# # Rescheduling of the expert gathers against the gate scatters, with new positions for the next layer's modulation dots

A Trainium2 kernel in raw Bass, reviewed for correctness before it was run.

## The reference

~~~python
import math
import jax
import jax.numpy as jnp
from jax import lax
import numpy as np
D_MODEL = 1024
BATCH = 1
SEQ = 128
DEPTH = 2
DEC_BATCH = 1
DEC_SEQ = 512
PAST_LEN = 128
GRID_W = 64
EPS = 1e-6
MIX_WIDTH = D_MODEL
POOL_WIDTH = D_MODEL // 4
POOL_GROUPS = 4
POOL_GROUP_DIM = POOL_WIDTH // POOL_GROUPS
POOL_WINDOWS = (2, 4, 8, 16)
GLA_HEADS = 4
GLA_DV = 64
GLA_DK = 32
GLA_WIDTH = GLA_HEADS * GLA_DV
GLA_GATE_RANK = 16
GLA_GATE_TAU = 16.0
GLA_CHUNK = 64
ATTN_HEADS = 8
ATTN_KV_HEADS = 2
ATTN_GROUP = ATTN_HEADS // ATTN_KV_HEADS
HEAD_DIM = 64
ATTN_WIDTH = ATTN_HEADS * HEAD_DIM
WINDOW = 128
ATTN_BLOCK = 128
ROPE_THETA = 10000.0
NEG_INF = -1e30
PEER_HEADS = 8
PEER_N_KEYS = 128
PEER_N_EXPERTS = PEER_N_KEYS * PEER_N_KEYS
PEER_QUERY_DIM = 128
PEER_TOPK = 16
PEER_TOKEN_BLOCK = 128
IN_SIZES = (POOL_WIDTH, GLA_HEADS * GLA_DK, GLA_HEADS * GLA_DK, GLA_WIDTH, GLA_WIDTH, GLA_GATE_RANK, GLA_GATE_RANK, ATTN_HEADS * HEAD_DIM, ATTN_KV_HEADS * HEAD_DIM, ATTN_KV_HEADS * HEAD_DIM)
IN_WIDTH = 1824
kernel_name = 'hybrid_pool_gla_swa_peer_dit_step'
def _rmsnorm(x, g):
    xf = x.astype(jnp.float32)
    y = xf * lax.rsqrt(jnp.mean(xf * xf, axis=-1, keepdims=True) + EPS)
    return (y * g.astype(jnp.float32)).astype(x.dtype)
def _split_proj(p):
    cuts = np.cumsum(IN_SIZES)[:-1].tolist()
    return jnp.split(p, cuts, axis=-1)
def _pool_mix(x, w, scale):
    B, T, _ = x.shape
    xg = x.reshape(B, T, POOL_GROUPS, POOL_GROUP_DIM)
    cs = jnp.concatenate([jnp.zeros((B, 1, POOL_GROUPS, POOL_GROUP_DIM), jnp.float32),
                          jnp.cumsum(xg.astype(jnp.float32), axis=1)], axis=1)
    t = jnp.arange(T)
    diffs = []
    for g, win in enumerate(POOL_WINDOWS):
        left = win // 2
        right = win - 1 - left
        lo = jnp.maximum(t - left, 0)
        hi = jnp.minimum(t + right + 1, T)
        csg = cs[:, :, g]
        mean = (csg[:, hi] - csg[:, lo]) / (hi - lo).astype(jnp.float32)[None, :, None]
        diffs.append(mean.astype(x.dtype) - xg[:, :, g])
    d = jnp.stack(diffs, axis=2)
    y = jnp.einsum('btgc,gcd->btgd', d, w)
    return y.reshape(B, T, POOL_WIDTH) * scale
def _gla_log_decay(z, w2, b2):
    B, T, _ = z.shape
    logit = (z @ w2 + b2).astype(jnp.float32)
    return (jax.nn.log_sigmoid(logit) / GLA_GATE_TAU).reshape(B, T, GLA_HEADS, GLA_DK)
def _gla_scan(q, k, v, log_a, s0):
    B, T, H, dk = q.shape
    dv = v.shape[-1]
    C = GLA_CHUNK
    nc = T // C
    def chunks(a):
        return a.astype(jnp.float32).reshape(B, nc, C, H, a.shape[-1]).transpose(1, 0, 3, 2, 4)
    qc, kc, vc, ac = chunks(q), chunks(k), chunks(v), chunks(log_a)
    causal = jnp.tril(jnp.ones((C, C), dtype=bool))[:, :, None]
    def step(S, inp):
        qb, kb, vb, ab = inp
        b = jnp.cumsum(ab, axis=2)
        inter = jnp.einsum('bhtd,bhde->bhte', qb * jnp.exp(b), S)
        diff = b[:, :, :, None, :] - b[:, :, None, :, :]
        decay = jnp.where(causal, jnp.exp(jnp.where(causal, diff, 0.0)), 0.0)
        scores = jnp.einsum('bhtd,bhsd,bhtsd->bhts', qb, kb, decay)
        intra = jnp.einsum('bhts,bhse->bhte', scores, vb)
        b_last = b[:, :, -1:, :]
        S_new = jnp.exp(b_last[:, :, 0, :])[..., None] * S + jnp.einsum('bhsd,bhse->bhde', kb * jnp.exp(b_last - b), vb)
        return S_new, inter + intra
    S, o = lax.scan(step, s0.astype(jnp.float32), (qc, kc, vc, ac))
    o = o.transpose(1, 0, 3, 2, 4).reshape(B, T, H, dv)
    return o.astype(v.dtype), S.astype(s0.dtype)
def _gla_bidir(q, k, v, la_f, la_b, s0_f, s0_b):
    o_f, s_f = _gla_scan(q, k, v, la_f, s0_f)
    rev = lambda a: jnp.flip(a, axis=1)
    o_b, s_b = _gla_scan(rev(q), rev(k), rev(v), rev(la_b), s0_b)
    return o_f + rev(o_b), s_f, s_b
def _gla_output(o, g, norm_g):
    B, T, H, dv = o.shape
    of = o.astype(jnp.float32)
    of = of * lax.rsqrt(jnp.mean(of * of, axis=-1, keepdims=True) + EPS)
    of = of * norm_g.reshape(H, dv).astype(jnp.float32)
    return of.reshape(B, T, H * dv).astype(o.dtype) * jax.nn.silu(g)
def _axial_rope(x, pos_row, pos_col):
    half = HEAD_DIM // 2
    nf = half // 2
    freqs = ROPE_THETA ** (-jnp.arange(nf, dtype=jnp.float32) / nf)
    def rot(xa, pos):
        ang = pos.astype(jnp.float32)[:, None] * freqs[None, :]
        cos = jnp.cos(ang)[None, :, None, :]
        sin = jnp.sin(ang)[None, :, None, :]
        x1, x2 = xa[..., :nf], xa[..., nf:]
        return jnp.concatenate([x1 * cos - x2 * sin, x1 * sin + x2 * cos], axis=-1)
    xf = x.astype(jnp.float32)
    return jnp.concatenate([rot(xf[..., :half], pos_row), rot(xf[..., half:], pos_col)], axis=-1).astype(x.dtype)
def _context_attention(q, k, v, sink):
    B, T, _, _ = q.shape
    nqb = T // ATTN_BLOCK
    scale = HEAD_DIM ** -0.5
    qb = q.reshape(B, nqb, ATTN_BLOCK, ATTN_KV_HEADS, ATTN_GROUP, HEAD_DIM).transpose(1, 0, 2, 3, 4, 5)
    sink_b = sink.reshape(ATTN_KV_HEADS, ATTN_GROUP).astype(jnp.float32)
    def one(qblk):
        s = jnp.einsum('bqgrd,bkgd->bgrqk', qblk, k).astype(jnp.float32) * scale
        sk = jnp.broadcast_to(sink_b[None, :, :, None, None], s.shape[:-1] + (1,))
        p = jax.nn.softmax(jnp.concatenate([s, sk], axis=-1), axis=-1)[..., :-1]
        return jnp.einsum('bgrqk,bkgd->bqgrd', p.astype(v.dtype), v)
    o = lax.map(one, qb)
    return o.transpose(1, 0, 2, 3, 4, 5).reshape(B, T, ATTN_WIDTH)
def _latent_attention(q, k, v, ck, cv, sink):
    B, T, _, _ = q.shape
    nb = T // ATTN_BLOCK
    scale = HEAD_DIM ** -0.5
    qb = q.reshape(B, nb, ATTN_BLOCK, ATTN_KV_HEADS, ATTN_GROUP, HEAD_DIM)
    pad = jnp.zeros((B, ATTN_BLOCK, ATTN_KV_HEADS, HEAD_DIM), k.dtype)
    def band(a):
        ap = jnp.concatenate([pad, a, pad], axis=1).reshape(B, nb + 2, ATTN_BLOCK, ATTN_KV_HEADS, HEAD_DIM)
        return jnp.concatenate([ap[:, :-2], ap[:, 1:-1], ap[:, 2:]], axis=2)
    kw, vw = band(k), band(v)
    blk = jnp.arange(nb)
    qpos = blk[:, None] * ATTN_BLOCK + jnp.arange(ATTN_BLOCK)[None, :]
    kpos = (blk[:, None] - 1) * ATTN_BLOCK + jnp.arange(3 * ATTN_BLOCK)[None, :]
    mask = ((jnp.abs(qpos[:, :, None] - kpos[:, None, :]) <= WINDOW)
            & (kpos >= 0)[:, None, :] & (kpos < T)[:, None, :])
    s_loc = jnp.einsum('bnqgrd,bnkgd->bngrqk', qb, kw).astype(jnp.float32) * scale
    s_loc = jnp.where(mask[None, :, None, None], s_loc, NEG_INF)
    s_ctx = jnp.einsum('bnqgrd,bkgd->bngrqk', qb, ck).astype(jnp.float32) * scale
    s_sink = jnp.broadcast_to(sink.reshape(ATTN_KV_HEADS, ATTN_GROUP).astype(jnp.float32)[None, None, :, :, None, None],
                              s_loc.shape[:-1] + (1,))
    p = jax.nn.softmax(jnp.concatenate([s_loc, s_ctx, s_sink], axis=-1), axis=-1)
    L = 3 * ATTN_BLOCK
    Lc = ck.shape[1]
    out = (jnp.einsum('bngrqk,bnkgd->bnqgrd', p[..., :L].astype(v.dtype), vw)
           + jnp.einsum('bngrqk,bkgd->bnqgrd', p[..., L:L + Lc].astype(v.dtype), cv))
    return out.reshape(B, T, ATTN_WIDTH)
def _peer(h, wq, subkeys, u, v):
    B, T, D = h.shape
    n = B * T
    hf = h.reshape(n, D)
    q = (hf @ wq).reshape(n, PEER_HEADS, 2, PEER_QUERY_DIM // 2)
    s = jnp.einsum('nhpd,hpkd->nhpk', q, subkeys).astype(jnp.float32)
    sv, si = lax.top_k(s, PEER_TOPK)
    cand = (sv[:, :, 0, :, None] + sv[:, :, 1, None, :]).reshape(n, PEER_HEADS, PEER_TOPK * PEER_TOPK)
    cand_idx = (si[:, :, 0, :, None] * PEER_N_KEYS + si[:, :, 1, None, :]).reshape(n, PEER_HEADS, PEER_TOPK * PEER_TOPK)
    top_v, top_pos = lax.top_k(cand, PEER_TOPK)
    experts = jnp.take_along_axis(cand_idx, top_pos, axis=-1)
    gates = jax.nn.softmax(top_v, axis=-1).astype(h.dtype)
    nblk = n // PEER_TOKEN_BLOCK
    xs = (hf.reshape(nblk, PEER_TOKEN_BLOCK, D),
          experts.reshape(nblk, PEER_TOKEN_BLOCK, PEER_HEADS * PEER_TOPK),
          gates.reshape(nblk, PEER_TOKEN_BLOCK, PEER_HEADS * PEER_TOPK))
    def blk_fn(args):
        xb, eb, gb = args
        act = jax.nn.gelu(jnp.einsum('td,tkd->tk', xb, u[eb]), approximate=False)
        return jnp.einsum('tk,tkd->td', gb * act, v[eb])
    y = lax.map(blk_fn, xs)
    return y.reshape(B, T, D)
def _trunk_layer(x, cvec, lp, ctx, pos):
    (w_ada, b_ada, n1, n2, w_in, pool_w, pool_scale, gla_w_f, gla_b_f, gla_w_b, gla_b_b,
     gla_norm, sink, w_out, peer_wq, peer_subkeys, peer_u, peer_v) = lp
    B, T, _ = x.shape
    sh1, sc1, gt1, sh2, sc2, gt2 = jnp.split(jax.nn.silu(cvec) @ w_ada + b_ada, 6, axis=-1)
    h = _rmsnorm(x, n1) * (1 + sc1) + sh1
    p_pool, gq, gk, gv, gg, gz_f, gz_b, aq, ak, av = _split_proj(h @ w_in)
    y_pool = _pool_mix(p_pool, pool_w, pool_scale)
    gq = gq.reshape(B, T, GLA_HEADS, GLA_DK) * GLA_DK ** -0.5
    gk = gk.reshape(B, T, GLA_HEADS, GLA_DK)
    gv = gv.reshape(B, T, GLA_HEADS, GLA_DV)
    la_f = _gla_log_decay(gz_f, gla_w_f, gla_b_f)
    la_b = _gla_log_decay(gz_b, gla_w_b, gla_b_b)
    aq = aq.reshape(B, T, ATTN_HEADS, HEAD_DIM)
    ak = ak.reshape(B, T, ATTN_KV_HEADS, HEAD_DIM)
    av = av.reshape(B, T, ATTN_KV_HEADS, HEAD_DIM)
    if ctx is None:
        s0 = jnp.zeros((B, GLA_HEADS, GLA_DK, GLA_DV), x.dtype)
        o, s_f, s_b = _gla_bidir(gq, gk, gv, la_f, la_b, s0, s0)
        y_attn = _context_attention(aq, ak, av, sink)
    else:
        ck, cv, s0_f, s0_b = ctx
        o, s_f, s_b = _gla_bidir(gq, gk, gv, la_f, la_b, s0_f, s0_b)
        pos_row, pos_col = pos
        aq = _axial_rope(aq, pos_row, pos_col)
        ak = _axial_rope(ak, pos_row, pos_col)
        y_attn = _latent_attention(aq, ak, av, ck, cv, sink)
    y_gla = _gla_output(o, gg, gla_norm)
    mix = jnp.concatenate([y_pool, y_gla, y_attn], axis=-1)
    x = x + gt1 * (mix @ w_out)
    h2 = _rmsnorm(x, n2) * (1 + sc2) + sh2
    x = x + gt2 * _peer(h2, peer_wq, peer_subkeys, peer_u, peer_v)
    return x, ak, av, s_f, s_b
def setup_inputs(seed: int = 0) -> dict:
    key = jax.random.key(seed)
    ks = jax.random.split(key, 27)
    D = D_MODEL
    def nrm(k, shape, s):
        return s * jax.random.normal(k, shape, jnp.float32)
    return {
        'x_prompt': nrm(ks[0], (BATCH, SEQ, D), 1.0),
        'x_sample': nrm(ks[1], (DEC_BATCH, DEC_SEQ, D), 1.0),
        'cache_k': nrm(ks[2], (DEC_BATCH, DEPTH, PAST_LEN, ATTN_KV_HEADS, HEAD_DIM), 1.0),
        'cache_v': nrm(ks[3], (DEC_BATCH, DEPTH, PAST_LEN, ATTN_KV_HEADS, HEAD_DIM), 1.0),
        'state_fwd': nrm(ks[4], (DEC_BATCH, DEPTH, GLA_HEADS, GLA_DK, GLA_DV), 0.5),
        'state_bwd': nrm(ks[5], (DEC_BATCH, DEPTH, GLA_HEADS, GLA_DK, GLA_DV), 0.5),
        'c': nrm(ks[6], (DEC_BATCH, D), 1.0),
        'c_ctx': nrm(ks[7], (D,), 1.0),
        'w_ada': nrm(ks[8], (DEPTH, D, 6 * D), 0.5 * D ** -0.5),
        'b_ada': nrm(ks[9], (DEPTH, 6 * D), 0.01),
        'norm1_g': 1.0 + nrm(ks[10], (DEPTH, D), 0.02),
        'norm2_g': 1.0 + nrm(ks[11], (DEPTH, D), 0.02),
        'w_in': nrm(ks[12], (DEPTH, D, IN_WIDTH), D ** -0.5),
        'pool_w': nrm(ks[13], (DEPTH, POOL_GROUPS, POOL_GROUP_DIM, POOL_GROUP_DIM), POOL_GROUP_DIM ** -0.5),
        'pool_scale': 1.0 + nrm(ks[14], (DEPTH, POOL_WIDTH), 0.1),
        'gla_gate_w_f': nrm(ks[15], (DEPTH, GLA_GATE_RANK, GLA_HEADS * GLA_DK), GLA_GATE_RANK ** -0.5),
        'gla_gate_b_f': nrm(ks[16], (DEPTH, GLA_HEADS * GLA_DK), 0.01),
        'gla_gate_w_b': nrm(ks[17], (DEPTH, GLA_GATE_RANK, GLA_HEADS * GLA_DK), GLA_GATE_RANK ** -0.5),
        'gla_gate_b_b': nrm(ks[18], (DEPTH, GLA_HEADS * GLA_DK), 0.01),
        'gla_norm_g': 1.0 + nrm(ks[19], (DEPTH, GLA_WIDTH), 0.02),
        'attn_sink': nrm(ks[20], (DEPTH, ATTN_HEADS), 0.5),
        'w_out': nrm(ks[21], (DEPTH, MIX_WIDTH, D), MIX_WIDTH ** -0.5),
        'peer_wq': nrm(ks[22], (DEPTH, D, PEER_HEADS * PEER_QUERY_DIM), D ** -0.5),
        'peer_subkeys': nrm(ks[23], (DEPTH, PEER_HEADS, 2, PEER_N_KEYS, PEER_QUERY_DIM // 2), (PEER_QUERY_DIM // 2) ** -0.5),
        'peer_u': nrm(ks[24], (DEPTH, PEER_N_EXPERTS, D), D ** -0.5),
        'peer_v': nrm(ks[25], (DEPTH, PEER_N_EXPERTS, D), D ** -0.5),
        'final_norm_g': 1.0 + nrm(ks[26], (D,), 0.02),
    }
def reference(x_prompt, x_sample, cache_k, cache_v, state_fwd, state_bwd, c, c_ctx,
              w_ada, b_ada, norm1_g, norm2_g, w_in, pool_w, pool_scale,
              gla_gate_w_f, gla_gate_b_f, gla_gate_w_b, gla_gate_b_b, gla_norm_g,
              attn_sink, w_out, peer_wq, peer_subkeys, peer_u, peer_v, final_norm_g):
    layer_params = (w_ada, b_ada, norm1_g, norm2_g, w_in, pool_w, pool_scale,
                    gla_gate_w_f, gla_gate_b_f, gla_gate_w_b, gla_gate_b_b, gla_norm_g,
                    attn_sink, w_out, peer_wq, peer_subkeys, peer_u, peer_v)
    xc = x_prompt
    c_ctx_b = c_ctx[None, None, :]
    ks_l, vs_l, sf_l, sb_l = [], [], [], []
    for l in range(DEPTH):
        lp = tuple(p[l] for p in layer_params)
        xc, k_l, v_l, s_f, s_b = _trunk_layer(xc, c_ctx_b, lp, None, None)
        ks_l.append(k_l)
        vs_l.append(v_l)
        sf_l.append(s_f)
        sb_l.append(s_b)
    y_prompt = _rmsnorm(xc, final_norm_g)
    new_cache_k = jnp.stack(ks_l, axis=1)
    new_cache_v = jnp.stack(vs_l, axis=1)
    new_state_fwd = jnp.stack(sf_l, axis=1)
    new_state_bwd = jnp.stack(sb_l, axis=1)
    n_lat = x_sample.shape[1]
    rows = n_lat // GRID_W
    pos = (jnp.repeat(jnp.arange(rows), GRID_W), jnp.tile(jnp.arange(GRID_W), rows))
    xs = x_sample
    c_b = c[:, None, :]
    for l in range(DEPTH):
        lp = tuple(p[l] for p in layer_params)
        ctx = (cache_k[:, l], cache_v[:, l], state_fwd[:, l], state_bwd[:, l])
        xs, _, _, _, _ = _trunk_layer(xs, c_b, lp, ctx, pos)
    y_sample = _rmsnorm(xs, final_norm_g)
    return (y_prompt, y_sample, new_cache_k, new_cache_v, new_state_fwd, new_state_bwd)
_drawn_inputs = setup_inputs
def setup_inputs(seed=0):
    import zlib
    import numpy as np
    out = dict(_drawn_inputs(seed))
    spreads = {}
    factors = {'cache_k': 4.115,
     'cache_v': 3.453,
     'state_fwd': 8.0,
     'state_bwd': 8.0,
     'norm2_g': 8.0,
     'pool_scale': 3.285,
     'gla_gate_b_f': 8.0,
     'gla_gate_b_b': 8.0,
     'gla_norm_g': 8.0,
     'attn_sink': 8.0,
     'peer_wq': 8.0,
     'peer_subkeys': 8.0,
     'peer_u': 8.0,
     'peer_v': 8.0,
     'final_norm_g': 2.788}
    for name, (base, spread) in spreads.items():
        noise = np.random.default_rng([zlib.crc32(name.encode()), seed]).standard_normal(out[name].shape)
        drawn = base * np.exp(spread * noise) if base else spread * noise
        out[name] = jnp.asarray(drawn.astype(out[name].dtype))
    for name, factor in factors.items():
        out[name] = (out[name] * factor).astype(out[name].dtype)
    return out
~~~

## The kernel before

This version passed the check below.

Parts that the change does not touch are left out, as marked.

~~~python
import numpy as np
import concourse.bass as bass
from concourse import mybir
F32 = mybir.dt.float32
BF16 = mybir.dt.bfloat16
U32 = mybir.dt.uint32
ALU = mybir.AluOpType
ACT = mybir.ActivationFunctionType
AX = mybir.AxisListType.X
P = 128
D = 1024
DEPTH = 2
KT = D // P
NB = 5
T = NB * P
TL = T - P
SEGS = ((0, P), (P, TL))
IN_W = 1824
HEADS, KVH, HD = 8, 2, 64
GH, GDK, GDV = 4, 32, 64
EPS = 1e-6
GRID_W = 64
NKEY = 128
TOPK = 16
PH = 8
SLOTS = PH * TOPK
N_EXP = NKEY * NKEY
GB = (0, 1)
DB = (2, 3, 4)
ORDER = DB + GB
NG = len(GB) * P
ND = len(DB) * P
JBLK = NKEY
UR, AR, VR, WR, GR = 4, 5, 4, 10, 5
ZERO_JS = 64
ZERO_DMAS = JBLK // ZERO_JS * 3
ADA_RING = 5
NMOD = 6 * KT
PAIRS = ((0, 1, 16), (1, 1, 8), (2, 1, 5), (3, 1, 4), (4, 1, 3), (5, 3, 2), (8, 8, 1))
NCAND = sum(n * m for _, n, m in PAIRS)
ROW_LEN = [m for _, n, m in PAIRS for _ in range(n)]
ROW_FROM = [sum(ROW_LEN[:r]) for r in range(TOPK)]
SHIFT = 10
NEG = -3.0e38
A_W, B_W = 768, 1056
PAD = 8
PADW = T + 4 * PAD
PSEG = (PAD, 3 * PAD + P)
def build(nc, a, out, depth=DEPTH):
    sems = []
    def sem(name):
        s = nc.alloc_semaphore(name)
        sems.append(s)
        return s
    def sb(name, width, dt=F32):
        return nc.alloc_sbuf_tensor(name, [P, width], dt)
# ... lines 57 to 61 left out
    arena = sb("arena", 16 * D)
    modT = sb("modT", DEPTH * 2 * NMOD)
    acols = sb("acols", DEPTH * (NMOD + 2 * KT))
    ident = sb("ident", P)
    identb = sb("identb", P, BF16)
# ... lines 67 to 80 left out
    ps = nc.alloc_psum_tensor("ps", [P, 8, 512], F32)
    modrow_d = nc.dram_tensor("modrow_d", (DEPTH, 2 * NMOD, P), F32, kind="Internal").ap()
    silu_d = nc.dram_tensor("silu_d", (1, 2 * D), F32, kind="Internal").ap()
    xs_d = nc.dram_tensor("xs_d", (NB, P, D), F32, kind="Internal").ap()
    gate_d = [nc.dram_tensor(f"gate_d{q}", (JBLK, P, ND), F32, kind="Internal").ap() for q in range(depth)]
    act_d = nc.dram_tensor("act_d", (JBLK, P, ND), F32, kind="Internal").ap()
# ... lines 87 to 95 left out
    hT = colsT[:, :].rearrange("p (k t) -> p k t", k=KT)
    mTs = [region(modT, q * 2 * NMOD, 2, 6, KT) for q in range(DEPTH)]
    b_cols = [region(acols, q * (NMOD + 2 * KT), 6, KT) for q in range(DEPTH)]
    n_cols = [region(acols, q * (NMOD + 2 * KT) + NMOD, 2, KT) for q in range(DEPTH)]
    mb = modbc[:, :].rearrange("p (v m d) -> p v m d", v=2, m=4)
    G1, SH2, A2, G2 = range(4)
# ... lines 102 to 166 left out
    pair_landed = [nc.alloc_semaphore(f"pair_landed{r}") for r in range(9)]
    g_sent = nc.alloc_semaphore("g_sent")
# ... lines 169 to 204 left out
    FIRST_MOD = 2 * KT
    def ada_col(lay, v, n):
        return modT[:, (lay * 2 + v) * NMOD + n:(lay * 2 + v) * NMOD + n + 1]
    def ada_dots(dve, c, lay, n, tile, silu_rows, junk):
        c.wait()
# ... lines 210 to 225 left out
    FIRST_TILES = [m * KT + k for k in range(KT) for m in range(2)]
# ... lines 227 to 307 left out
    for l in range(depth):
        mT = mTs[l]
        UNITS = ("ak", "aq0", "aq1", "swk", "aq2", "sw0", "aq3", "sw1", "av", "sw2", "sw3", "kc",
                 "gz", "gq", "log0", "gk", "log1", "p0", "p1", "gv0", "gv1", "gv2", "gv3", "gv4", "mod", "conv0", "conv1",
                 "gt0", "gt1")
        EARLY_UNITS = UNITS.index("kc") + 1
        BY_ACT = {n: 0 if n[:2] in ("sw", "kc", "lo", "mo") else 2 if n[:2] == "gv" else 1 for n in UNITS}
        BY_DVE = {n: 0 if n[:2] == "gv" else 2 if n[:2] == "lo" else 1 for n in UNITS}
        AT = {n: i for i, n in enumerate(UNITS)}
        ACT_AT = {n: sum(BY_ACT[m] for m in UNITS[:i + 1]) for i, n in enumerate(UNITS)}
        DVE_AT = {n: sum(BY_DVE[m] for m in UNITS[:i + 1]) for i, n in enumerate(UNITS)}
# ... lines 319 to 324 left out
        ZERO_STEP = 8
        PB = (1, 2, 3, 4, 0)
        NPAIR = 4 * NB
        pairs_ = [(p // NB, PB[p % NB]) for p in range(NPAIR)]
        PSTEPS = NPAIR + 3
        CACHE = -1
# ... lines 331 to 359 left out
        NP_ = len(prob)
        S = region(rows, 0, 10, 256)
# ... lines 362 to 369 left out
        ADA_STEP = (2, 3, 3, 3, 2, 1, 2, 2)
        ADA_EARLY = NMOD - FIRST_MOD - sum(ADA_STEP)
# ... lines 372 to 388 left out
        with nc.Block() as block:
            @block.sync
            def _(sp):
# ... lines 392 to 424 left out
                if l == 0:
                    for i in range(2, sum(ADA_STEP)):
                        load_ada2(i)
                    sp.wait_ge(ada_used, NMOD - FIRST_MOD)
                for dst, src in ((pw, a["pool_w"][l]), (S[:, 1], a["sf"][l]), (S[:, 8], a["sb"][l])):
                    sp.dma_start(dst, src).then_inc(st_landed, 16)
# ... lines 431 to 436 left out
                sp.wait_ge(u_dve, DVE_AT["mod"])
                sp.dma_start(modrow_d[l], modt[0:2 * NMOD]).then_inc(stored, 16)
                sp.wait_ge(S_ready, len(ups))
                for h in range(GH):
# ... lines 441 to 490 left out
            def _(pe):
# ... lines 492 to 538 left out
                def turn_mod():
                    free("mod")
                    pe.wait_ge(mod_ready, 1)
                    pe.transpose(ps[0:2 * NMOD, 6, 0:P], modT[:, l * 2 * NMOD:(l + 1) * 2 * NMOD], ident[:, :]).then_inc(u_mm, 1)
                def turn_gla(n):
                    t = int(n[2])
# ... lines 545 to 844 left out
            def _(dve):
# ... lines 846 to 852 left out
                def step_ada(s):
# ... lines 854 to 859 left out
                    if s == len(ADA_STEP) - 1:
                        if l == 0:
                            dve.wait_ge(ada_used, NMOD - FIRST_MOD)
                            c.wait()
                        ada_finish(dve, c, l, 2, 6)
                        dve.sem_inc(mod_ready, 1)
                def evac(n):
# ... lines 867 to 891 left out
                    elif n == "mod":
                        dve.tensor_copy(modt[0:2 * NMOD], ps[0:2 * NMOD, 6, 0:P]).then_inc(u_dve, 1)
                    elif n[:2] == "gt":
                        dve.tensor_copy(mixT[:, 2 + int(n[2]), 0:P], ps[:, 7, 0:P]).then_inc(u_dve, 1)
# ... lines 896 to 898 left out
                def head_max(p):
                    j, b = pairs_[p]
                    for g in range(2):
                        i = 2 * p + g
                        dve.wait_ge(s_done, i + 1)
                        c.done(dve.tensor_reduce(mx[:, i:i + 1], ps[:, g, 0:len(keys[b]) * P], AX, ALU.max))
                    c.wait()
                    i = slice(2 * p, 2 * p + 2)
# ... lines 907 to 924 left out
                    c.link(dve.tensor_tensor(den[:, i], den[:, i], es[:, i], ALU.add))
                    dve.reciprocal(den[:, i], den[:, i]).then_inc(rd_ready, 1)
                def refs(dst, cc, w, at):
                    n = T // w
                    v = lambda q: q.rearrange("p b (g w) -> p (b g) w", w=w)
                    return dve.tensor_tensor(v(dst), v(cc), v(cc)[:, :, at:at + 1].to_broadcast([P, n, w]), ALU.subtract)
                q3 = gqT.rearrange("p (b t) -> p b t", b=NB)
                k3 = gkT.rearrange("p (b t) -> p b t", b=NB)
                f = lambda q: q.rearrange("p b c -> p (b c)")
                def gla_part(s):
                    if s == 4:
                        dve.wait_ge(la_act, 1)
                        for dr, la in ((0, laF), (1, laB)):
                            c.done(dve.scalar_tensor_tensor(out=la, in0=la, scalar=0.0, in1=l1w[:, dr], op0=ALU.min, op1=ALU.subtract))
                        c.wait()
                        for b in range(NB):
                            for la, cc in ((laF, cF), (laB, eB)):
                                c.done(dve.tensor_tensor_scan(cc[:, b], ones[:, :], la[:, b * P:(b + 1) * P], 0.0, ALU.mult, ALU.add))
                        c.wait()
                        c.link(dve.tensor_copy(tB[:, 0:5], eB[:, :, 127]))
                        c.link(dve.tensor_tensor(f(eB), f(eB), laB, ALU.subtract))
                    if s == 5:
                        c.done(refs(QF1, cF, 32, 15))
                        c.done(refs(KB1, eB, 32, 16))
                        c.wait()
                        for s_, d_ in ((QF1, KF1), (KB1, QB1)):
                            c.link(dve.tensor_scalar(s_, s_, 1280.0, -1280.0, ALU.min, ALU.max))
                            c.link(dve.tensor_copy(d_, s_))
                        c.done(dve.tensor_tensor(KFE, cF[:, :, 127:128].to_broadcast([P, NB, P]), cF, ALU.subtract))
                        c.done(dve.tensor_tensor(QB0, tB[:, 0:5].unsqueeze(2).to_broadcast([P, NB, P]), eB, ALU.subtract))
                    if s == 6:
                        c.done(refs(L2F, cF, 128, 63))
                        c.done(refs(L2B, eB, 128, 64))
                        c.done(refs(L3F, cF, 64, 31))
                        c.done(refs(L3B, eB, 64, 32))
                        c.wait()
                        dve.sem_inc(d_ready, 1)
                    if s == 8:
                        dve.wait_ge(e_ready, 8)
                        for arr, w in ((KFE, k3), (KBE, k3), (QF1, q3), (KF1, k3), (QB1, q3), (KB1, k3), (QF0, q3), (QB0, q3)):
                            c.done(dve.tensor_tensor(arr, arr, w, ALU.mult))
                    if s == 9:
                        dve.wait_ge(e_ready, 18)
                        for arr, left_, right in ((L2F, k3, q3), (L2B, q3, k3)):
                            c.done(dve.tensor_tensor(arr[:, :, 0:64], arr[:, :, 0:64], left_[:, :, 0:64], ALU.mult))
                            c.done(dve.tensor_tensor(arr[:, :, 64:P], arr[:, :, 64:P], right[:, :, 64:P], ALU.mult))
                        v = lambda q: q.rearrange("p b (g w) -> p (b g) w", w=64)
                        for arr, left_, right in ((L3F, k3, q3), (L3B, q3, k3)):
                            c.done(dve.tensor_tensor(v(arr)[:, :, 0:32], v(arr)[:, :, 0:32], v(left_)[:, :, 0:32], ALU.mult))
                            c.done(dve.tensor_tensor(v(arr)[:, :, 32:64], v(arr)[:, :, 32:64], v(right)[:, :, 32:64], ALU.mult))
                        c.wait()
                        dve.sem_inc(qk_ready, 1)
                    if s == 13:
                        dve.wait_ge(sg_ready, 1)
                        c.link(dve.tensor_tensor(f(sg), f(sg), f(gg), ALU.mult))
                        c.link(dve.tensor_tensor(sg, sg, gnorm.unsqueeze(1).to_broadcast([P, NB, 256]), ALU.mult))
                    if s == OUT_STEP:
                        dve_rstd(dve, c, ssg, 1.0 / GDV, gm_ready, gy_ready, msg, yg, zg)
                        h4 = lambda q: f(q).rearrange("p (g e) -> p g e", e=GDV)
                        c.link(dve.tensor_tensor(h4(oS), h4(oS), yg.unsqueeze(2).to_broadcast([P, NB * GH, GDV]), ALU.mult))
                        c.link(dve.tensor_tensor(f(oS), f(oS), f(sg), ALU.mult))
                        dve.sem_inc(gla_ready, 1)
                def keys_out(q):
                    dve.wait_ge(kt_done, q + 1)
                    if q == 1:
                        dve.wait_ge(u_done, 2)
                    dve.tensor_copy(kTok, ps[:, 6, :].rearrange("p (i t) -> p i t", i=4)).then_inc(kt_sb, 1)
                def state_out(r):
                    dve.wait_ge(u_done, r + 1)
                    if r == 0:
                        dve.wait_ge(gn_landed, 32)
                        dve.wait_ge(st_landed, 48)
                    for i in range(2):
                        b, dr = ups[2 * r + i]
                        n = 2 * r + i
                        um = ps[:, 7 - r % 2, i * 256:(i + 1) * 256]
                        if b == 0:
                            dve.tensor_tensor(S[:, 9 * dr], um, bdm, ALU.mult).then_inc(S_ready, 1)
                            continue
                        c.link(dve.tensor_tensor(uw, um, bdm, ALU.mult))
                        src, dst, dec = (b, b + 1, totF) if dr == 0 else (4 + b, 3 + b, tB)
                        dve.scalar_tensor_tensor(out=S[:, dst], in0=S[:, src], scalar=dec[:, b:b + 1], in1=uw,
                                                 op0=ALU.mult, op1=ALU.add).then_inc(S_ready, 1)
                        dve.wait_ge(S_ready, n + 1)
                mF = gmask[:, 0:P].unsqueeze(1).to_broadcast([P, GH, P])
                mB = gmask[:, P:2 * P].unsqueeze(1).to_broadcast([P, GH, P])
                pq = ps[:, 6:8, :].rearrange("p a (h c) -> p (a h) c", c=256)
                def chunk_probs(b):
                    dve.wait_ge(gs_done, 2 * b + 2)
                    if b >= 2:
                        dve.wait_ge(go_done, b - 1)
                    c.done(dve.tensor_tensor(Pm[:, b % 2], pq[:, :, 0:P], mF, ALU.mult))
                    c.link(dve.tensor_tensor(Pw, pq[:, :, P:2 * P], mB, ALU.mult))
                    dve.tensor_tensor(Pm[:, b % 2], Pm[:, b % 2], Pw, ALU.add).then_inc(P_ready, 1)
                    dve.wait_ge(P_ready, b + 1)
                def chunk_copy(b):
                    dve.wait_ge(go_done, b + 1)
                    dve.tensor_copy(oS[:, b], ps[:, 6, 0:256]).then_inc(o_copied, 1)
                    dve.wait_ge(o_copied, b + 1)
                    c.link(dve.tensor_tensor(oQ[:, b], oS[:, b], oS[:, b], ALU.mult))
                    c.link(dve.tensor_reduce(ssg[:, b * GH:(b + 1) * GH], oQ[:, b].rearrange("p (g e) -> p g e", e=GDV), AX, ALU.add))
                if l > 0:
                    normed_rows(dve, c)
                    for k in range(KT):
                        turned_prompt(dve, mT, k)
                dve.wait_ge(pads_ready, 5)
                for u, n in enumerate(UNITS[:EARLY_UNITS]):
                    evac(n)
                    early_ada(u)
                if l == 0:
                    dve.wait_ge(ada_used, ADA_EARLY)
                    c.wait()
                c.link(dve.tensor_scalar(nsink, nsink, -1.0, None, ALU.mult))
                for s in range(PSTEPS):
                    evac(SLOT2.get(s - 1))
                    if s == KT0_STEP + 1:
                        state_out(0)
                    if s == KT0_STEP + 2:
                        keys_out(1)
                        state_out(2)
                    if SC0_STEP <= s - 1 < SC0_STEP + NB:
                        chunk_copy(s - 1 - SC0_STEP)
                    if 1 <= s <= NPAIR:
                        denominators(s - 1)
                    if s < NPAIR:
                        head_max(s)
                    evac(SLOT1.get(s))
                    if s == KT0_STEP:
                        keys_out(0)
                    if KT0_STEP < s <= KT0_STEP + 2:
                        state_out(2 * (s - KT0_STEP) - 1)
                    if SC0_STEP <= s < SC0_STEP + NB:
                        chunk_probs(s - SC0_STEP)
                    gla_part(s)
                    if 1 <= s <= NPAIR:
                        copy_probs(s - 1)
                    step_ada(s)
        barrier()
        R2 = 2 * PH
        WO = (2, 3, 4, 0, 1)
        QUNITS = [(b, 1, 4 * i, 4, 2 + i) for b in DB for i in range(2)] + [(0, 2, 2 * i, 2, 2 + i % 2) for i in range(4)]
        OP_BANKS = (6, 2, 0, 0, 0)
        TR_BANKS = (4, 2, 2, 2, 2)
        HT_COUNT = (KT, 2 * KT, 3 * KT, 3 * KT + 2, 3 * KT + 4)
        NQ = len(QUNITS)
        Y_BANKS = (2, 3, 4, 5, 6, 7)
        qTb = region(proj, 0, NB, PH, P)
        sc2 = region(proj, 5120, R2, NKEY)
        hot = region(proj, 5120, PH, TOPK, TOPK)
        cand2 = region(proj, 5120, PH, NCAND)
        cand = region(proj, 7168, PH, NCAND)
        rise = region(proj, 7680, PH, TOPK)
        back = region(proj, 7808, PH, TOPK)
        ijU = region(proj, 7168, 2, SLOTS).bitcast(U32)
        ijF = region(proj, 7424, 2, SLOTS)
        topv = region(proj, 7968, PH, TOPK)
        posF = region(proj, 8096, PH, TOPK)
        packed = region(proj, 8224, PH, TOPK)
        zs = region(proj, 8352, PH)
        rz = region(proj, 8360, PH)
        packU = region(proj, 8224, SLOTS).bitcast(U32)
        siF = region(proj, 8368, R2, TOPK)
        siU = region(proj, 8624, R2, TOPK).bitcast(U32)
        posU = region(proj, 8624, PH, TOPK).bitcast(U32)
        sv = region(proj, 8880, R2, TOPK)
        skT = region(proj, 9136, PH, NKEY)
        scH = (region(modbc, 3 * D, PH, NKEY), region(modbc, 7 * D, PH, NKEY))
        utab = region(arena, 0, UR, KT, P)
        hidden = region(arena, UR * D, AR, ND)
        gring = region(arena, UR * D + AR * ND, GR, ND)
        vtab = region(arena, 8192, VR, D)
        wT = region(arena, 8192 + VR * D, WR, ND)
        pairs_ring = [region(rows, 2 * D, 2 * D), region(proj, 0, 2 * D), region(proj, 2 * D, 2 * D),
                      region(modbc, D, 2 * D), region(modbc, 5 * D, 2 * D)]
        BASE = len(pairs_ring)
        pairs_ring += [region(arena, 8192 + q * 2 * D, 2 * D) for q in range(4)]
        RING = len(pairs_ring)
        dots = region(rows, 4 * D, len(GB), SLOTS)
        coef = region(rows, 4 * D + NG, len(GB), SLOTS)
        ysum = [hT[:, :, q * P:(q + 1) * P] for q in range(2)]
        late_junk = region(proj, 6 * D, D)
        late_ada = [region(proj, q * D, D) for q in (7, 8)]
        late_silu = [modbc[:, q:q + D] for q in (3 * D, 7 * D)]
        NPAIRS = len(GB) * SLOTS
        LAG = 2
        PAIR_J, N_U, N_WIDE = 42, 84, 76
        STEPS = 10
        SC_PE = {7: 3, 13: 4}
        SC_OUT = {6: 2, 12: 3, 21: 4}
        EXP_AT = {11: 1, 19: 2, 29: 3, 40: 4}
        HEADS_FIRST, PAIRS_HEAD = 9, 5
        ADA_PAIR = [12 + 3 * n // 2 for n in range(NMOD)]
        ADA_J = [max(PAIR_J + ADA_PAIR[n - 2] + 4, 50) if n >= 2 else 46 for n in range(NMOD)]
        def slot(n):
            return n % RING if n < N_WIDE else n % BASE
        slots = [slot(n) for n in range(NPAIRS)]
        before = [max([p for p in range(n) if slots[p] == slots[n]], default=None) for n in range(NPAIRS)]
        def landings(n):
            return 16 * (landed_before[slots[n]] + slots[:n].count(slots[n]) + 1)
        def pairs_upto(j):
            return min(NPAIRS, N_U + ((NPAIRS - N_U) * (j + 1) + 119) // 120)
        def u_bank(j):
            return j % 2 if j < 6 else j % 4 if j < 32 else j % 8
        def u_prior(j):
            return max([p for p in range(j) if u_bank(p) == u_bank(j)], default=None)
        def sc_row(r):
            return scH[r // PH][:, r % PH]
        SENT0 = l * 16 * len(DB) * SLOTS
        SENT_ALL = SENT0 + 16 * len(DB) * SLOTS
        with nc.Block() as block:
            @block.sync
            def _(sp):
                def load_u(j):
                    if j >= JBLK:
                        return
                    if j == 0:
                        sp.wait_ge(wo_mm, NB - 1)
                    if j >= UR:
                        sp.wait_ge(ut_mm, j - UR + 1)
                    sp.dma_start(utab[:, j % UR], a["peer_ut"][l, j]).then_inc(ut_landed[j % UR], 16)
                def keep_hidden(j):
                    sp.wait_ge(ut_gelu, j + 1)
                    sp.dma_start(act_d[j], hidden[:, j % AR]).then_inc(act_kept[j % AR], 16)
                def load_v(j):
                    if j >= JBLK:
                        return
                    if j >= VR:
                        sp.wait_ge(vt_mm, j - VR + 1)
                    sp.dma_start(vtab[:, j % VR], a["peer_uv"][(l * NKEY + j) * P:(l * NKEY + j + 1) * P, D:2 * D]).then_inc(
                        vt_landed[j % VR], 16)
                def load_hidden(j):
                    if j >= JBLK:
                        return
                    if j >= WR:
                        sp.wait_ge(vt_mm, j - WR + 1)
                    sp.wait_ge(act_kept[j % AR], 16 * (j // AR + 1))
                    sp.dma_start(wT[:, j % WR], act_d[j]).then_inc(act_back[j % WR], 16)
                def load_g(j):
                    if j >= JBLK:
                        return
                    if j == 0:
                        sp.wait_ge(g_sent, SENT_ALL)
                    if j >= GR:
                        sp.wait_ge(ut_gated, j - GR + 1)
                    sp.dma_start(gring[:, j % GR], gate_d[l][j]).then_inc(gm_landed[j % GR], 16)
                def mod_rows(dst_m, src_m, n):
                    src = bass.AP(tensor=modrow_d.tensor, offset=l * 12 * D + src_m * D, ap=[[0, P], [6 * D, 2], [1, n * D]])
                    dst = modbc[:, :].rearrange("p (v n) -> p v n", v=2)[:, :, dst_m * D:(dst_m + n) * D]
                    return sp.dma_start(dst, src)
                def gate_row(v):
                    src = bass.AP(tensor=modrow_d.tensor, offset=(l * 12 + v * 6 + 2) * D, ap=[[0, P], [1, D]])
                    return sp.dma_start(mb[:, v, G1], src)
                def load_ada(n):
                    if n >= 2:
                        sp.wait_ge(ada_used, n - 1)
                    sp.dma_start(late_ada[n % 2], a["w_adaT"][l + 1, n]).then_inc(w_landed[n % 2], 16)
                gate_row(1).then_inc(loaded, 16)
                sp.wait_ge(loaded, 16)
                sp.dma_start(w_q, a["w_q"][l].rearrange("(k p) n -> p k n", p=P)).then_inc(wq_landed, 16)
                gate_row(0).then_inc(rows_landed, 16)
                mod_rows(SH2, 3, 2).then_inc(rows_landed, 16)
                sp.dma_start(xb[:, 0:DB[0]], (a["x"] if l == 0 else xs_d)[0:DB[0]].rearrange("b p d -> p b d")).then_inc(x_landed, 16)
                sp.dma_start(skT, a["skT"][l]).then_inc(sk_landed, 16)
                for j in range(UR):
                    load_u(j)
                sp.wait_ge(x_ready, NB)
                mod_rows(G1, 5, 1).then_inc(g2_landed, 16)
                for j in range(JBLK):
                    keep_hidden(j)
                    load_u(UR + j)
                    if l + 1 < depth:
                        if j == ADA_J[0]:
                            sp.wait_ge(routed, 2)
                            for v in range(2):
                                src = bass.AP(tensor=silu_d.tensor, offset=v * D, ap=[[0, P], [1, D]])
                                sp.dma_start(late_silu[v], src).then_inc(silu_landed, 16)
                        for n in range(NMOD):
                            if ADA_J[n] == j:
                                load_ada(n)
                    if j == JBLK - 4:
                        sp.wait_ge(row_used, N_WIDE)
                        sp.wait_ge(q_mm, NQ)
                        for q in range(VR):
                            load_v(q)
                        for q in range(WR):
                            load_hidden(q)
                for j in range(GR):
                    load_g(j)
                for j in range(JBLK):
                    load_g(GR + j)
                    load_v(VR + j)
                    load_hidden(WR + j)
            @block.gpsimd
            def _(pool):
                gate_flat = gate_d[l].rearrange("j i t -> (j i t)").rearrange("(n o) -> n o", o=1)
                def scatter(d, h):
                    b = DB[d]
                    n = d * PH + h
                    if h == 0:
                        pool.wait_ge(ij_ready, d + 1)
                    else:
                        pool.wait_ge(g_sent, SENT0 + 16 * TOPK * n)
                    for q in range(TOPK):
                        s = b * SLOTS + h * TOPK + q
                        pool.indirect_dma_start(gate_flat, bass.IndirectOffsetOnAxis(ap=eidx[:, s:s + 1], axis=0),
                                                gates[:, s:s + 1], None, compute_op=ALU.add).then_inc(g_sent, 16)
                def fetch(n):
                    b, q = GB[n // SLOTS], n % SLOTS
                    if n == 0:
                        pool.wait_ge(routed, 1)
                        pool.wait_ge(sc_mm, NB)
                        pool.wait_ge(q_mm, NQ)
                    if q == 0 and n > 0:
                        pool.wait_ge(routed, 2)
                    if before[n] is not None:
                        pool.wait_ge(row_used, before[n] + 1)
                    pool.indirect_dma_start(pairs_ring[slots[n]], None, a["peer_uv"], bass.IndirectOffsetOnAxis(
                        ap=eidx[:, b * SLOTS + q:b * SLOTS + q + 1], axis=0)).then_inc(pair_landed[slots[n]], 16)
                n = 0
                for i in range(len(DB) * PH):
                    scatter(i // PH, i % PH)
                    if i >= HEADS_FIRST:
                        for _ in range(PAIRS_HEAD):
                            fetch(n)
                            n += 1
                while n < NPAIRS:
                    fetch(n)
                    n += 1
            @block.vector
            def _(dve):
                c = Chain(dve, dve_step)
                def residual(i):
                    b = WO[i]
                    v = min(b, 1)
                    if i == 0:
                        dve.wait_ge(loaded, 16)
                    if b in GB:
                        dve.wait_ge(x_landed, 16)
                        dve.wait_ge(rows_landed, 32)
                    if i > 0:
                        dve.wait_ge(wo_mm, i)
                    bank = OP_BANKS[i]
                    c.link(dve.tensor_tensor(rb[:, b], ps[:, bank:bank + 2, :].rearrange("p a n -> p (a n)"), mb[:, v, G1], ALU.mult))
                    dve.tensor_tensor(xb[:, b], xb[:, b], rb[:, b], ALU.add).then_inc(x_ready, 1)
                def mean(i):
                    b = WO[i]
                    dve.wait_ge(sums_ready, i + 1)
                    dve.tensor_scalar(col(ms, b), col(ss, b), 1.0 / D, EPS, ALU.mult, ALU.add).then_inc(ms_made, 1)
                def normed(i):
                    b = WO[i]
                    v = min(b, 1)
                    m, y, z = col(ms, b), col(yy, b), col(zz, b)
                    dve.wait_ge(ms_made, i + 1)
                    dve.wait_ge(root_made, i + 1)
                    c.link(dve.tensor_tensor(z, y, y, ALU.mult))
                    c.link(dve.tensor_tensor(z, z, m, ALU.mult))
                    c.link(dve.tensor_scalar(z, z, -0.5, 1.5, ALU.mult, ALU.add))
                    c.link(dve.tensor_tensor(y, y, z, ALU.mult))
                    if b in DB:
                        dve.tensor_scalar(rb[:, b], xb[:, b], y, None, ALU.mult).then_inc(xn_ready, 1)
                        return
                    c.link(dve.scalar_tensor_tensor(out=rb[:, b], in0=xb[:, b], scalar=y, in1=mb[:, v, A2],
                                                    op0=ALU.mult, op1=ALU.mult))
                    dve.tensor_tensor(rb[:, b], rb[:, b], mb[:, v, SH2], ALU.add).then_inc(xn_ready, 1)
                def pairs():
                    c.link(dve.tensor_copy(siF, siU))
                    at = 0
                    for i0, ni, nj in PAIRS:
                        c.done(dve.tensor_tensor(
                            cand[:, :, at:at + ni * nj].rearrange("p h (i j) -> p h i j", j=nj),
                            sv[:, 0:PH, i0:i0 + ni].unsqueeze(3).to_broadcast([P, PH, ni, nj]),
                            sv[:, PH:R2, 0:nj].unsqueeze(2).to_broadcast([P, PH, ni, nj]), ALU.add))
                        at += ni * nj
                    c.done(dve.tensor_tensor(rise, siF[:, 0:PH], ranks[:, TOPK:2 * TOPK].unsqueeze(1).to_broadcast([P, PH, TOPK]), ALU.add))
                    c.wait()
                    c.link(dve.tensor_tensor(rise[:, :, 1:], rise[:, :, 1:], siF[:, 0:PH, 0:TOPK - 1], ALU.subtract))
                def first_index():
                    c.link(dve.tensor_tensor(hot, posF.unsqueeze(3).to_broadcast([P, PH, TOPK, TOPK]),
# ... lines 1303 to 1343 left out
                def route(k, step):
                    b = ORDER[k]
                    if step == 0:
                        dve.wait_ge(sc_ready, k + 1)
                        for r in range(R2):
                            c.done(dve.max(sv[:, r, 0:8], sc_row(r)))
                        c.wait()
                    elif step == 1:
# ... lines 1352 to 1355 left out
                    elif step == 3:
                        for r in range(R2):
                            c.done(dve.max(sv[:, r, 8:16], sc2[:, r]))
                        c.wait()
                    elif step == 4:
# ... lines 1361 to 1364 left out
                    elif step == 5:
                        for h in range(PH):
                            c.done(dve.max(topv[:, h, 0:8], cand[:, h]))
                        c.wait()
                        for h in range(PH):
# ... lines 1370 to 1372 left out
                    elif step == 6:
                        for h in range(PH):
                            c.done(dve.max(topv[:, h, 8:16], cand2[:, h]))
                        c.wait()
                        for h in range(PH):
# ... lines 1378 to 1450 left out
                def late_dots(n):
# ... lines 1452 to 1454 left out
                    ada_dots(dve, c, l + 1, n, late_ada[n % 2], late_silu, late_junk)
                for n in range(N_U):
                    pair(n)
                    if n == 3:
                        gated(NB - 1)
                    if l + 1 < depth:
                        for m in range(NMOD):
                            if ADA_PAIR[m] == n:
                                late_dots(m)
                if l + 1 < depth:
                    dve.wait_ge(ada_used, NMOD)
                    c.wait()
                    ada_finish(dve, c, l + 1, 0, 2)
                done = N_U
                for j in range(JBLK):
                    dve.wait_ge(gm_landed[j % GR], 16 * (j // GR + 1))
# ... lines 1471 to 1475 left out
                    for n in range(done, upto):
                        pair(n)
                    done = max(done, upto)
                dve.wait_ge(vt_mm, JBLK - 1)
                for d, b in enumerate(DB):
# ... lines 1481 to 1487 left out
            def _(act):
# ... lines 1489 to 1566 left out
                for j in range(JBLK):
# ... lines 1568 to 1575 left out
                    if j in EXP_AT:
                        exps(EXP_AT[j])
                    if PAIR_J <= j < PAIR_J + N_U:
                        if j == PAIR_J:
                            act.wait_ge(routed, 1)
                        weigh(j - PAIR_J)
                for n in range(N_U, NPAIRS):
                    if n == SLOTS:
                        act.wait_ge(routed, 2)
# ... lines 1585 to 1719 left out
def constants():
# ... lines 1721 to 1747 left out
    ranks = np.tile(np.concatenate([first, np.diff(first, prepend=0.0) * 2 ** SHIFT]).astype(np.float32), (P, 1))
    iota128 = np.tile(np.arange(NKEY, dtype=np.float32), (P, 1))
# ... lines 1750 to 1752 left out
def layout(i):
    f = {k: np.ascontiguousarray(v) for k, v in i.items()}
    L = DEPTH
# ... lines 1756 to 1764 left out
    d["c_rows"] = np.stack([f["c_ctx"].reshape(D), f["c"].reshape(D)])
    d["w_adaT"] = f["w_ada"].transpose(0, 2, 1).reshape(L, NMOD, P, D)
    d["acols"] = np.concatenate([np.concatenate([f["b_ada"][q].reshape(NMOD, P).T, f["norm1_g"][q].reshape(KT, P).T,
                                                 f["norm2_g"][q].reshape(KT, P).T], 1) for q in range(L)], 1)
    d["w_in"] = f["w_in"][:, :, order]
# ... lines 1770 to 1798 left out
OUTS = {"y": (NB, P, D), "ck": (DEPTH, P, P), "cv": (DEPTH, P, P), "sf": (DEPTH, GH, GDK, GDV), "sb": (DEPTH, GH, GDK, GDV)}
DEBUG = {}
def kernel(**inputs):
# ... lines 1802 to 1805 left out
    a = {k: nc.dram_tensor("in_" + k, v.shape, mybir.dt.from_np(v.dtype), kind="ExternalInput").ap() for k, v in arrays.items()}
    o = {k: nc.dram_tensor("out_" + k, s, F32, kind="ExternalOutput").ap() for k, s in OUTS.items()}
# ... lines 1808 to 1814 left out
~~~

## The change

The GpSimd queue should send all 24 gate scatters of the three dense blocks before it gathers any expert row, so that the dense gate table is ready earlier. The pair pipeline therefore starts later in the U sweep, at step 64 instead of 42. It runs 62 pairs there instead of 84, 54 of them in the wide ring. The 48 modulation dots of the next layer are spread over those 62 pairs, and each weight load is placed just behind the pair whose dot frees its buffer.

~~~diff
--- before.py
+++ after.py
@@ -1106,16 +1106,16 @@
         late_ada = [region(proj, q * D, D) for q in (7, 8)]
         late_silu = [modbc[:, q:q + D] for q in (3 * D, 7 * D)]
         NPAIRS = len(GB) * SLOTS
         LAG = 2
-        PAIR_J, N_U, N_WIDE = 42, 84, 76
+        PAIR_J, N_U, N_WIDE = 64, 62, 54
         STEPS = 10
         SC_PE = {7: 3, 13: 4}
         SC_OUT = {6: 2, 12: 3, 21: 4}
         EXP_AT = {11: 1, 19: 2, 29: 3, 40: 4}
-        HEADS_FIRST, PAIRS_HEAD = 9, 5
-        ADA_PAIR = [12 + 3 * n // 2 for n in range(NMOD)]
-        ADA_J = [max(PAIR_J + ADA_PAIR[n - 2] + 4, 50) if n >= 2 else 46 for n in range(NMOD)]
+        HEADS_FIRST, PAIRS_HEAD = 24, 0
+        ADA_PAIR = [4 + 9 * n // 8 for n in range(NMOD)]
+        ADA_J = [PAIR_J + ADA_PAIR[max(n - 2, 0)] + 1 for n in range(NMOD)]
         def slot(n):
             return n % RING if n < N_WIDE else n % BASE
         slots = [slot(n) for n in range(NPAIRS)]
         before = [max([p for p in range(n) if slots[p] == slots[n]], default=None) for n in range(NPAIRS)]
~~~

## The check

The check is the build for the chip, then a run in the instruction-level simulator with its race detector on. The run must end, and the outputs must be finite and agree with the reference within bounds. The ways it can end:

A. it passes
B. a data race: two accesses to the same memory (SBUF, PSUM or DRAM) that nothing orders, a PSUM bank conflict among them
C. a semaphore race: a wait that different increments can meet, or an increment or clear that is not ordered with a wait and can change what the wait sees
D. deadlock or hang: instructions wait on each other for ever, whether the build finds the cycle, the simulator stops, or the run times out
E. NaN or inf turns up in an output or on the way
F. wrong values: finite, but they differ from the reference by more than the check allows
G. a read of memory that was never written or still holds another tile's data, or an access out of bounds
H. the build refuses the kernel: no space, an operand or instruction that the hardware rules do not allow, or a check of the builder such as low-precision accumulation
I. the chip stops the program with an error

## The review, before the run

Only schedule constants change, so the risks are cycles between engines, ring reuse and coverage. Bodies such as `pair`, `weigh` and `gated` are not shown; they are read through their call sites.

**Coverage of the modulation dots.** `4 + 9 * n // 8` for n = 0..47 is strictly increasing from 4 to 56, below `N_U` = 62, so every `late_dots(m)` runs once. `ADA_J` is 69, 69, 69, 70, ... up to 64 + 54 + 1 = 119. It never decreases and stays below 124, so all 48 loads are issued in order. `dve.wait_ge(ada_used, NMOD)` can be met.

**Cycle sync → DVE → ACT.** `load_ada(n)` sits at j = 64 + x + 1, with x = `ADA_PAIR[n-2]`, and waits for `ada_used` ≥ n-1, hence for `pair(x)`.
- With `LAG` = 2 that pair should need `weigh(x-2)`, at ACT step 62 + x. Even `weigh(x)`, at 64 + x, is behind sync's position.
- While sync is blocked, `load_u(UR + j)` has already gone out and five `hidden` slots give ACT room to go on.

**Cycle DVE → sync → ACT.** `late_dots(0)` blocks after `pair(4)` and needs the load at j = 69. That needs `ut_gelu` ≥ 70, so ACT must have finished `weigh(4)`, whose dot belongs to `pair(4)`.
- This is the tightest case, and it closes. The old spacing had the same margin: a load at `PAIR_J + ADA_PAIR[n] + 1` in many trips.
- For n ≥ 2, `ADA_PAIR[n] - ADA_PAIR[n-2]` is at least 2, so the new load comes at or before `PAIR_J + ADA_PAIR[n] - 1`.
- At j = 69, `load_ada(2)` follows loads 0 and 1 in program order, so its wait for `ada_used` ≥ 1 can be met.

**`late_ada` over routing scratch.** `proj` 7168..9216 also holds `topv`, `zs`, `sv` and the start of `skT`. `sp.wait_ge(routed, 2)` still precedes loads 0 and 1. Step 69 also follows `weigh(4)`, whose dot is issued after `gated(NB - 1)` at n = 3. That is one pair later than before (46 was `PAIR_J + 4`). Loads n ≥ 2 are ordered by `ada_used`. `late_junk` looks DVE-only.

**Gather ring.** For n < 54 the slot is n % 9, then n % 5.
- `before[54]`..`before[59]` are 49, 45, 46, 47, 48, 54, all at least four behind, so two pairs of lag cannot starve the fetch.
- `landings(n)` counts from `slots` itself and follows the change.

**Wide slots against `vtab` and `wT`.** Sync waits `row_used` ≥ 54 at j = 124, which covers every fetch with n < 54.
- It needs about `pair(55)`, with `weigh(53)` at ACT step 117. DVE runs to pair 61 before it waits for any `gm_landed`, so the wait ends.
- `N_U - N_WIDE` = 8 and `PAIR_J + N_U` = 126, both as before.

**Pool queue.** i runs to 23, so with `HEADS_FIRST` = 24 nothing is interleaved and the `while` fetches all 256 pairs.
- Scatters wait only on `ij_ready` and `g_sent`. DVE is not seen to wait for Pool before its pairs, and sync reaches step 69 without Pool.
- The `h == 0` scatters still skip the `g_sent` wait. Blocks differ in token column, and the (0,7) to (1,0) boundary already ran back to back.
- Each later `g_sent` threshold equals everything issued so far, so no mix of increments can meet it early. This agrees with the Trainium skill's DMA page, where only the full count means landed.

**ACT.** `exps(4)` at 40 precedes 64. The wait for `routed` ≥ 1 at 64 needs only routing work, which does not depend on weighing.

**V sweep.** `pairs_upto(119)` = 62 + 194 = 256, at most two pairs per step. ACT's tail starts from `N_U`, so every pair is weighed once.

**Numerics.** Pair order and accumulation order are unchanged.

Least trusted: the j = 69 step, where the `routed` wait, three loads and the first `ada_used` wait meet.

A 91%, B 2%, C 1%, D 4%, E 0.3%, F 1%, G 0.3%, H 0.2%, I 0.2%.

Forecast: A.

## The result

The version passed the check.

## An earlier try

An earlier version of this change deadlocked:

~~~text
DeadlockException: Deadlock detected!
simulate(): machine quiescent with 12 timeline(s) still parked — deadlock:
  core 0 I-11821: parked on SemWait { wait: SyncWait { sync_type: semaphore, id: 129, ant_name: Some("ut_landed3"), wait_mode: sem_ge_imm, wait_value: Some(208), wait_reg: None }, receive_overhead_ns: 12 }
  core 0 I-26879: parked on DeviceAcquire { device: Engine { engine: DVE, component: WAIT_STAGE }, role: OTHER, parts: DeviceParts { mask: 65535, mode: 0 } }
  core 0 I-3067: parked on SemWait { wait: SyncWait { sync_type: semaphore, id: 164, ant_name: Some("routed"), wait_mode: sem_ge_imm, wait_value: Some(2), wait_reg: None }, receive_overhead_ns: 0 }
  core 0 I-5513: parked on SemWait { wait: SyncWait { sync_type: semaphore, id: 165, ant_name: Some("row_used"), wait_mode: sem_ge_imm, wait_value: Some(1), wait_reg: None }, receive_overhead_ns: 8 }
  core 0 I-7520: parked on SemWait { wait: SyncWait { sync_type: semaphore, id: 224, ant_name: Some("coef_made"), wait_mode: sem_ge_imm, wait_value: Some(1), wait_reg: None }, receive_overhead_ns: 7 }
[cut]
~~~

From that version to this one:

~~~diff
--- before.py
+++ after.py
@@ -1107,20 +1107,20 @@
         late_silu = [modbc[:, q:q + D] for q in (3 * D, 7 * D)]
         NPAIRS = len(GB) * SLOTS
         LAG = 2
         PAIR_J, N_U, N_WIDE = 64, 62, 54
         STEPS = 10
         SC_PE = {7: 3, 13: 4}
         SC_OUT = {6: 2, 12: 3, 21: 4}
         EXP_AT = {11: 1, 19: 2, 29: 3, 40: 4}
         HEADS_FIRST, PAIRS_HEAD = 24, 0
-        ADA_PAIR = [6 + 3 * n for n in range(NMOD)]
-        ADA_J = [max(PAIR_J + ADA_PAIR[n - 2] + 4, 50) if n >= 2 else 46 for n in range(NMOD)]
+        ADA_PAIR = [4 + 9 * n // 8 for n in range(NMOD)]
+        ADA_J = [PAIR_J + ADA_PAIR[max(n - 2, 0)] + 1 for n in range(NMOD)]
         def slot(n):
             return n % RING if n < N_WIDE else n % BASE
         slots = [slot(n) for n in range(NPAIRS)]
         before = [max([p for p in range(n) if slots[p] == slots[n]], default=None) for n in range(NPAIRS)]
         def landings(n):
             return 16 * (landed_before[slots[n]] + slots[:n].count(slots[n]) + 1)
         def pairs_upto(j):
             return min(NPAIRS, N_U + ((NPAIRS - N_U) * (j + 1) + 119) // 120)
         def u_bank(j):
~~~

## Which parts matter

Each of these was run through the same check:

- the change without its part at lines 1110 to 1110 (from `PAIR_J, N_U, N_WIDE = 42, 84, 76`) of the kernel before: passed the check
- the change without its part at lines 1115 to 1117 (from `HEADS_FIRST, PAIRS_HEAD = 9, 5`) of the kernel before: deadlocked ("DeadlockException: Deadlock detected! / simulate(): machine quiescent with 12 timeline(s) still parked — deadlock: /   core 0 I-11909: parked on SemWait { wait: SyncWait { sync_type: semaphore, id: 129, ant_name: Some("ut_landed3"), wait_mode: sem_ge_imm, wait_value: Some(208), wait_reg: None }, receive_overhead_ns: 12 }")

## Why

The change passes because the next layer's first two weight loads now also sit at trips that follow `PAIR_J`. The earlier try and one of the partial runs show what happens when they do not.

**The broken schedule.** The earlier try had `PAIR_J` = 64 but kept `ADA_J[0]` = 46. In trip 46, sync runs `keep_hidden(46)`, then `load_u(50)`, then `sp.wait_ge(routed, 2)`. `load_u(51)` comes only in trip 47, behind that wait.
- The printed wait for `ut_landed3` at 208 fits tile 51 exactly: 51 % 4 = 3, and 16 * (51 // 4 + 1) = 208.
- With U tiles ending at 50, ACT cannot reach its step 64, where `weigh(0)` stands.
- The wait for `coef_made` at 1 fits DVE in an early pair. DVE reaches `gated(NB - 1)` only after `pair(3)`.
- `row_used` at 1 fits Pool at fetch 9, whose `before` is 0.

So sync waits for DVE, DVE for ACT, ACT for PE, and PE for a load that sync has not issued. The increments of `routed` and `coef_made` are in omitted lines, so those links are inferred from the parked waits and the visible order.

**Why the new position holds.** `ADA_J[0]` is 64 + 4 + 1 = 69. `keep_hidden(69)` needs `ut_gelu` at 70. ACT's step 68, with `weigh(4)`, comes before that. If `weigh(n)` waits for the dot of pair n, DVE is already past `gated(NB - 1)`, and `routed` at 2 does not hold sync for long.

**The other side.** `late_dots(0)` follows `pair(4)` and needs the load of trip 69. ACT's gelu of step 69 must come before `weigh(5)`, because pair 5 is behind that dot on DVE. One trip later, 70, would need `weigh(5)` first and should close a cycle. This was not run and rests on the same reading of `weigh`.

**Coverage.** `4 + 9 * n // 8` ends at 56, below 62, so all 48 dots run and `dve.wait_ge(ada_used, NMOD)` can be met. In the earlier try `6 + 3 * n` stays below 62 only for n up to 18, which is 19 dots. The old `12 + 3 * n // 2` with `N_U` = 62 gives 34. Either would leave that wait unmet for ever. This second stop was never reached, since the first came earlier.

**The partial runs.**
- With the old lines 1115 to 1117 kept beside `PAIR_J` = 64, the run deadlocked, and its printed wait is again `ut_landed3` at 208. `ADA_J[0]` is 46 there too.
- That run had `HEADS_FIRST, PAIRS_HEAD` at 9, 5 and the earlier try had 24, 0. Both stopped at the same place, so Pool's order was neither the cause nor a cure.
- With the old `PAIR_J` = 42, `N_U` = 84 and the new lines 1115 to 1117, the run passed. The new formula then gives trip 47, which moves with `PAIR_J`.

**The ring.** `before` and `landings` are computed from `slots`, so 54 wide pairs need no further edit. `sp.wait_ge(row_used, N_WIDE)` at j = 124 moves with `N_WIDE` and guards the overlap with `vtab` and `wT`.

**Not settled.** The new `ADA_PAIR` and `ADA_J` lines were never run one without the other. No run shows how much margin the +1 has.

## On a chip

The pass does not show that the schedule is faster on a chip. The Trainium skill's DMA page says nothing holds an accumulating DMA's bytes between its read and its write, and each `h == 0` scatter is sent without a `g_sent` wait; its safety rests on disjoint columns in `eidx`, whose construction is in omitted lines.

## The review in hindsight

The forecast was right. The deciding step placed trip 69 against both sides: "Step 69 also follows `weigh(4)`, whose dot is issued after `gated(NB - 1)` at n = 3", and `late_dots(0)` needing that trip's load. The earlier try broke the first relation. The review also named j = 69 as the least trusted place; its `routed` wait is the one that the old constant put in trip 46, where the machine stopped.

One statement is wrong: "sync reaches step 69 without Pool". By the review's own argument `keep_hidden(69)` follows `weigh(4)`, so it needs pair 4 and therefore Pool's fetch 4. With `HEADS_FIRST` = 24 that fetch comes after all 24 scatters. The forecast survives because the scatters wait only on `ij_ready` and `g_sent`, and the first fetches on `routed` at 1, `sc_mm` and `q_mm`. None of these is seen to need a later trip of sync's loop.

The review could also have counted how far ACT runs while sync is parked: `UR` = 4 tiles past the blocked trip. That number helps to bound how early the `routed` wait may stand and explains the parked tile 51.

## What to carry to other kernels

When one engine's start step moves, recompute every blocking wait in another engine's loop that depends on it; a fixed trip number such as 46 that was safe at start 42 deadlocked at start 64. Count how many ring loads are already out when the queue blocks, and check that the work the wait needs lies within them. Check the position from both sides, and check that the last scheduled item still falls inside a shortened loop.
